# A change to a kernel

A Trainium2 kernel in Tile. Each change is traced through the code before it is run; then its result is given, and at the end why.

## The inputs

From the reference program:

~~~python
D_MODEL = 2048
BATCH = 1
SEQ = 256
DEPTH = 1
HEAD_DIM = 128
MOBA_HEADS = D_MODEL // (2 * HEAD_DIM)
MOBA_BLOCK = 256
MOBA_TOPK = 3
MOBA_Q_CHUNK = 64
DIFF_HEADS = D_MODEL // (4 * HEAD_DIM)
DIFF_V_DIM = 2 * HEAD_DIM
DIFF_Q_BLOCK = 128
ROT_DIM = HEAD_DIM // 4
ROPE_THETA = 500000.0
D_FF = 4 * D_MODEL
PLE_DIM = 256
NORM_EPS = 1e-6
MOBA_WIDTH = MOBA_HEADS * HEAD_DIM
DIFF_QK_WIDTH = DIFF_HEADS * 2 * HEAD_DIM
DIFF_V_WIDTH = DIFF_HEADS * DIFF_V_DIM
IN_WIDTH = 3 * MOBA_WIDTH + 2 * DIFF_QK_WIDTH + DIFF_V_WIDTH + 2 * D_MODEL
kernel_name = "hybrid_moba_diffattn_gated_block"
F32 = jnp.float32
_drawn_inputs = setup_inputs
def setup_inputs(seed: int = 0) -> dict:
    key = jax.random.key(seed)
    ks = jax.random.split(key, 24)
    n = lambda k_, shape, s: jax.random.normal(k_, shape, F32) * s
    gain = lambda k_, dim: 1.0 + 0.02 * jax.random.normal(k_, (DEPTH, dim), F32)
    return {
        "x": n(ks[0], (BATCH, SEQ, D_MODEL), 1.0),
        "p": n(ks[1], (DEPTH, BATCH, SEQ, PLE_DIM), 1.0),
        "w_in": n(ks[2], (DEPTH, D_MODEL, IN_WIDTH), D_MODEL ** -0.5),
        "w_br_moba": n(ks[3], (DEPTH, MOBA_WIDTH, D_MODEL), MOBA_WIDTH ** -0.5),
        "w_br_diff": n(ks[4], (DEPTH, DIFF_V_WIDTH, D_MODEL), DIFF_V_WIDTH ** -0.5),
        "w_out": n(ks[5], (DEPTH, D_MODEL, D_MODEL), D_MODEL ** -0.5),
        "lambda_q1": n(ks[6], (DEPTH, HEAD_DIM), 0.1),
        "lambda_k1": n(ks[7], (DEPTH, HEAD_DIM), 0.1),
        "lambda_q2": n(ks[8], (DEPTH, HEAD_DIM), 0.1),
        "lambda_k2": n(ks[9], (DEPTH, HEAD_DIM), 0.1),
        "diff_subln_g": gain(ks[10], DIFF_V_DIM),
        "g_mix_pre": gain(ks[11], D_MODEL),
        "g_mix_post": gain(ks[12], D_MODEL),
        "w_up": n(ks[13], (DEPTH, D_MODEL, D_FF), D_MODEL ** -0.5),
        "w_down": n(ks[14], (DEPTH, D_FF, D_MODEL), D_FF ** -0.5),
        "g_mlp_pre": gain(ks[15], D_MODEL),
        "g_mlp_post": gain(ks[16], D_MODEL),
        "w_ple_proj": n(ks[17], (DEPTH, PLE_DIM, D_MODEL), PLE_DIM ** -0.5),
        "w_ple_gate": n(ks[18], (DEPTH, D_MODEL, D_MODEL), D_MODEL ** -0.5),
        "g_ple_pre": gain(ks[19], D_MODEL),
        "g_ple_post": gain(ks[20], D_MODEL),
    }
def setup_inputs(seed=0):
    import zlib
    import numpy as np
    out = dict(_drawn_inputs(seed))
    spreads = {}
    factors = {'diff_subln_g': 4.232,
     'g_mix_post': 4.345,
     'g_mlp_pre': 13.602,
     'g_mlp_post': 19.779,
     'g_ple_pre': 34.001,
     'g_ple_post': 26.587}
    for name, (base, spread) in spreads.items():
        noise = np.random.default_rng([zlib.crc32(name.encode()), seed]).standard_normal(out[name].shape)
        drawn = base * np.exp(spread * noise) if base else spread * noise
        out[name] = __import__('jax').numpy.asarray(drawn.astype(out[name].dtype))
    for name, factor in factors.items():
        out[name] = (out[name] * factor).astype(out[name].dtype)
    return out
~~~

## The kernel

This version passes the check below.

~~~python
import math
from collections import deque
from contextlib import ExitStack
import numpy as np
import concourse.bass as bass
import concourse.tile as tile
from concourse import mybir
from concourse._compat import with_exitstack
F32 = mybir.dt.float32
F32R = mybir.dt.float32r
I32 = mybir.dt.int32
AF = mybir.ActivationFunctionType
ALU = mybir.AluOpType
AX = mybir.AxisListType
PSUM = bass.MemoryType.PSUM
P = 128
T = 256
D = 2048
NT = D // P
DFF = 8192
PLE = 256
HD = 128
ROT = 32
HALF = 16
THETA = 500000.0
EPS = 1e-6
CW = 512
KT = 2
LAMBDA_INIT = 0.8 - 0.6 * math.exp(-0.3 * 0)
SCALE = HD ** -0.5
NEG = -3.0e38
NB = 8
NRAW = 5
AHEAD = 6
TRAIL = 3
C_ID = 0
C_MASK = 128
C_COS = 384
C_SIN = 448
C_END = 512
def shape_constants():
    c = np.zeros((P, C_END), np.float32)
    c[:, C_ID:C_ID + P] = np.eye(P, dtype=np.float32)
    i = np.arange(P)
    c[:, C_MASK + P:C_MASK + 2 * P] = np.where(i[None, :] <= i[:, None], np.float32(0), np.float32(NEG))
    inv = np.float32(1.0) / np.power(np.float32(THETA), np.arange(HALF, dtype=np.float32) * np.float32(2.0) / np.float32(ROT))
    ang = np.arange(T, dtype=np.float32)[:, None] * inv.astype(np.float32)[None, :]
    cos, sin = np.cos(ang).astype(np.float32), np.sin(ang).astype(np.float32)
    for m in range(2):
        r = slice(m * P, (m + 1) * P)
        c[:, C_COS + m * ROT:C_COS + (m + 1) * ROT] = np.concatenate([cos[r], cos[r]], 1)
        c[:, C_SIN + m * ROT:C_SIN + (m + 1) * ROT] = np.concatenate([-sin[r], sin[r]], 1)
    return c
class Chunk:
    def __init__(self, w, kts, col, src, lead=0, trail=0):
        self.w, self.kts, self.col, self.src = w, kts, col, src
        self.post = self.hook = self.ahead = None
        self.script = {}
        self.fine = len(kts) == 2
        n = len(kts) // KT
        self.subs = [kts[i * KT:(i + 1) * KT] for i in range(n)]
        both = [(s, m) for s in range(lead, n - trail) for m in range(2)]
        self.order = [(s, 0) for s in range(lead)] + [(s, 1) for s in range(lead)] + both
        self.order += [(s, m) for m in range(2) for s in range(n - trail, n)]
@with_exitstack
def tile_hybrid_block(ctx: ExitStack, tc: tile.TileContext, a, out: bass.AP):
    nc = tc.nc
    pe, act, dve = nc.tensor, nc.scalar, nc.vector
    x_d = a["x"][0]
    p_d = a["p"][0, 0]
    w_in, w_bm, w_bd, w_out = a["w_in"][0], a["w_br_moba"][0], a["w_br_diff"][0], a["w_out"][0]
    w_up, w_down, w_pp, w_pg = a["w_up"][0], a["w_down"][0], a["w_ple_proj"][0], a["w_ple_gate"][0]
    cst = ctx.enter_context(tc.tile_pool(name="cst", bufs=1))
    wp = ctx.enter_context(tc.tile_pool(name="wp", bufs=1))
    tp = ctx.enter_context(tc.tile_pool(name="tp", bufs=1))
    sm = ctx.enter_context(tc.tile_pool(name="sm", bufs=4))
    ps = ctx.enter_context(tc.tile_pool(name="ps", bufs=1, space=PSUM))
    ctx.enter_context(tc.manual_schedule())
    def aux(name):
        return ps.tile([P, 512], F32, name=name, tag="aux", bufs=4)
    con = cst.tile([P, C_END], F32, name="con")
    ident = con[:, C_ID:C_ID + P]
    mask = con[:, C_MASK:C_MASK + 2 * P]
    gT = [cst.tile([P, NT], F32, name=f"gT{i}") for i in range(3)]
    gr = [cst.tile([NT, P], F32, name=f"gr{i}") for i in range(3)]
    lamv = cst.tile([P, 4, HD], F32, name="lamv")
    gsub = cst.tile([P, 2 * HD], F32, name="gsub")
    lam = cst.tile([P, 1], F32, name="lam")
    nc.sync.dma_start(con[:, 0:P], a["consts"][:, 0:P])
    nc.scalar.dma_start(gr[0], a["g_mix_pre"][0].rearrange("(k p) -> k p", p=P))
    def load_small():
        for i, g in ((1, "g_mlp_pre"), (2, "g_ple_pre")):
            nc.sync.dma_start(gr[i], a[g][0].rearrange("(k p) -> k p", p=P))
        nc.sync.dma_start(con[:, P:C_END], a["consts"][:, P:C_END])
        for i, n in enumerate(("lambda_q1", "lambda_k1", "lambda_q2", "lambda_k2")):
            nc.sync.dma_start(lamv[:, i, :], a[n][0:1, :].to_broadcast([P, HD]))
        nc.sync.dma_start(gsub, a["diff_subln_g"][0:1, :].to_broadcast([P, 2 * HD]))
    def setup_gain(i):
        g_ps = aux("g_ps")
        pe.transpose(g_ps[:, 0:NT], gr[i], ident[0:NT, 0:NT])
        dve.tensor_copy(gT[i], g_ps[:, 0:NT])
    def setup_lambda():
        lp = sm.tile([P, 2, HD], F32, name="lp", bufs=1)
        lv = lamv.rearrange("p (a b) d -> p a b d", b=2)
        dve.tensor_mul(lp, lv[:, :, 0, :], lv[:, :, 1, :])
        ls = sm.tile([P, 2], F32, name="ls", bufs=1)
        dve.tensor_reduce(ls, lp, AX.X, ALU.add)
        le = sm.tile([P, 2], F32, name="le", bufs=1)
        act.activation(le, ls, AF.Exp)
        nl = sm.tile([P, 1], F32, name="nl", bufs=1)
        dve.tensor_sub(nl, le[:, 1:2], le[:, 0:1])
        dve.tensor_scalar(lam, nl, -LAMBDA_INIT, None, op0=ALU.add)
        dve.tensor_scalar(gsub, gsub, 1.0 - LAMBDA_INIT, None, op0=ALU.mult)
    def rstd(ss, n, out_ap, tag, rest=None):
        w = ss.shape[-1]
        v = sm.tile([P, w], F32, name="v", tag=f"v{tag}", bufs=2)
        dve.tensor_scalar(v, ss, -0.5 / n, -0.5 * EPS if rest is None else rest, op0=ALU.mult, op1=ALU.add)
        y = sm.tile([P, w], F32, name="y", tag=f"y{tag}", bufs=2)
        dve.tensor_scalar(y.bitcast(I32), v.bitcast(I32), -0.5, 519526879.0, op0=ALU.mult, op1=ALU.add)
        t = sm.tile([P, w], F32, name="t", tag=f"t{tag}", bufs=2)
        for i in range(3):
            if w == 1:
                dve.tensor_scalar(t, v, y, y, op0=ALU.mult, op1=ALU.mult)
            else:
                dve.tensor_mul(t, y, y)
                dve.tensor_mul(t, t, v)
            dve.scalar_tensor_tensor(out_ap if i == 2 else y, t, 1.5, y, op0=ALU.add, op1=ALU.mult)
    class Tbuf:
        def __init__(self, tag, name):
            self.t = [tp.tile([P, 4, 2, T], F32R, name=f"{name}{i}", tag=tag, bufs=4) for i in range(4)]
            self.hi = [t[:, :, 0, :] for t in self.t]
            self.lo = [t[:, :, 1, :] for t in self.t]
        def get(self, kt, m):
            g, j = divmod(kt, 4)
            s = slice(m * P, (m + 1) * P)
            return self.hi[g][:, j, s], self.lo[g][:, j, s]
        def both(self, kt):
            return self.t[kt // 4][:, kt % 4].rearrange("p a t -> p (a t)")
    def split(hi, lo, src):
        act.activation(hi, src, AF.Copy)
        dve.tensor_sub(lo, src, hi.bitcast(F32))
    def turn(src):
        t_ps = aux("t_ps")
        for j in range(4):
            pe.transpose(t_ps[:, j * P:(j + 1) * P], src[:, j * P:(j + 1) * P], ident)
        return t_ps.rearrange("p (j t) -> p j t", j=4)
    def turned(t_ps, dst, kg, m, gain=None, js=range(4)):
        s = slice(m * P, (m + 1) * P)
        if gain is None:
            split(dst.hi[kg][:, :, s], dst.lo[kg][:, :, s], t_ps)
            return
        g = [gT[gain][:, 4 * kg + j:4 * kg + j + 1] for j in range(4)]
        for j in js:
            act.activation(dst.hi[kg][:, j, s], t_ps[:, j], AF.Copy, scale=g[j])
        for j in js:
            dve.scalar_tensor_tensor(dst.lo[kg][:, j, s], t_ps[:, j], g[j], dst.hi[kg][:, j, s].bitcast(F32),
                                     op0=ALU.mult, op1=ALU.subtract)
    chunks = []
    todo = []
    conv = {}
    state = {"load": 0, "head": 0, "conv": 0, "used": 0}
    tasks = deque()
    raws = {}
    def load(i, j=None):
        c, s = todo[i]
        kts = c.subs[s]
        n = len(kts)
        if i not in raws:
            raws[i] = wp.tile([P, KT, CW], F32, name="raw", tag="raw", bufs=NRAW)
        src = c.w[kts[0] * P:(kts[0] + n) * P, c.col:c.col + CW].rearrange("(k p) c -> p k c", p=P)
        k = slice(0, n) if j is None else slice(j, j + 1)
        nc.sync.dma_start(raws[i][:, k, :], src[:, k])
        state["load"] = max(state["load"], i + 1)
    def loads(i):
        while state["load"] <= i:
            load(state["load"])
    def head(i, cut=None):
        c, s = todo[i]
        n = len(c.subs[s])
        loads(i)
        if cut in (None, 0):
            hi = wp.tile([P, KT, CW], F32R, name="whi", tag="whi", bufs=NB)
            lo = wp.tile([P, KT, CW], F32R, name="wlo", tag="wlo", bufs=NB)
            conv[i] = (hi, lo, raws.pop(i), [slice(j, j + 1) for j in range(n)] if i < 2 else [slice(0, n)])
        hi, lo, raw, cuts = conv[i]
        for j in cuts if cut is None else cuts[cut:cut + 1]:
            act.activation(hi[:, j], raw[:, j], AF.Copy)
    def low(i, cut=None):
        hi, lo, raw, cuts = conv[i]
        for j in cuts if cut is None else cuts[cut:cut + 1]:
            dve.tensor_sub(lo[:, j], raw[:, j], hi[:, j].bitcast(F32))
        if cut in (None, len(cuts) - 1):
            conv[i] = (hi, lo)
    def heads(i):
        last = min(i, state["used"] + NB - 1, len(todo) - 1)
        while state["head"] <= last:
            head(state["head"])
            state["head"] += 1
    def ensure(i):
        last = min(i, state["used"] + NB - 1, len(todo) - 1)
        while state["conv"] <= last:
            heads(state["conv"])
            low(state["conv"])
            state["conv"] += 1
    def hd(c, s):
        assert c.base + s < state["used"] + NB and state["head"] == c.base + s
        heads(c.base + s)
    def lw(c, s):
        assert state["conv"] == c.base + s
        ensure(c.base + s)
    def tick():
        for t in list(tasks):
            if next(t, "end") == "end":
                tasks.remove(t)
    def finish(t):
        if t in tasks:
            for _ in t:
                pass
            tasks.remove(t)
    def start(t):
        tasks.append(t)
        return t
    def plan(cs):
        for c in cs:
            c.base = len(todo)
            todo.extend((c, s) for s in range(len(c.subs)))
    def run(c):
        n = len(c.subs)
        acc = [ps.tile([P, CW], F32, name=f"acc{m}", tag="acc", bufs=4) for m in range(2)]
        left = {s: 2 for s in range(n)}
        done = [0, 0]
        for s, m in c.order:
            i = c.base + s
            if c.hook:
                c.hook(s, m)
            ensure(i + (c.ahead(s, m) if c.ahead else AHEAD))
            hi, lo = conv[i]
            for j, kt in enumerate(c.subs[s]):
                ah, al = c.src.get(kt, m)
                first = done[m] == 0
                done[m] += 1
                last = done[m] == len(c.kts)
                pe.matmul(acc[m], lhsT=ah, rhs=hi[:, j, :], start=first, stop=False)
                pe.matmul(acc[m], lhsT=ah, rhs=lo[:, j, :], start=False, stop=False)
                pe.matmul(acc[m], lhsT=al, rhs=hi[:, j, :], start=False, stop=last)
            left[s] -= 1
            if left[s] == 0:
                del conv[i]
                state["used"] = max(state["used"], i + 1)
            if done[m] == len(c.kts) and c.post:
                c.post(m, acc[m])
            if m == 1 or left[s] or c.fine:
                tick()
            for f in c.script.get((s, m), ()):
                f()
    def run_t(c):
        n = len(c.subs)
        acc = [ps.tile([P, 2, T], F32, name=f"acct{q}", tag="acc", bufs=4) for q in range(4)]
        groups = [[0, 1]] + [[i] for i in range(2, n - 2)] + [[n - 2, n - 1]]
        for ss in groups:
            ensure(c.base + ss[0] + AHEAD)
            for q in range(4):
                ws = slice(q * P, (q + 1) * P)
                for s in ss:
                    hi, lo = conv[c.base + s]
                    for j, kt in enumerate(c.subs[s]):
                        mv = c.src.both(kt)
                        first, last = kt == c.kts[0], kt == c.kts[-1]
                        pe.matmul(acc[q].rearrange("p a t -> p (a t)"), lhsT=hi[:, j, ws], rhs=mv, start=first, stop=False)
                        pe.matmul(acc[q][:, 0], lhsT=lo[:, j, ws], rhs=mv[:, 0:T], start=False, stop=last)
                    if q == 3:
                        del conv[c.base + s]
                        state["used"] = c.base + s + 1
                if ss[-1] == n - 1:
                    c.post(q, acc[q])
            for s in ss:
                tick()
    ph1 = ctx.enter_context(ExitStack())
    gp = ph1.enter_context(tc.tile_pool(name="gp", bufs=1))
    ph2 = ph1.enter_context(ExitStack())
    at = ph2.enter_context(tc.tile_pool(name="at", bufs=1))
    uT = Tbuf("A", "u")
    oT = Tbuf("B", "o")
    x_sb = [gp.tile([P, 2, 2, CW], F32, name=f"x{i}", tag="xg", bufs=2) for i in range(2)]
    rs1 = cst.tile([P, 2], F32, name="rs1")
    qT, kT, V = {}, {}, {}
    def post_qk(u, store, name):
        st = at.tile([P, 2, CW], F32, name="st", tag="st", bufs=2)
        def rope():
            r = st.rearrange("p m (h d) -> p m h d", d=HD)
            t1 = at.tile([P, 2, 4, ROT], F32, name="t1", tag="t1", bufs=1)
            t2 = at.tile([P, 2, 4, ROT], F32, name="t2", tag="t2", bufs=1)
            cs = con[:, C_COS:C_COS + 2 * ROT].rearrange("p (m d) -> p m d", m=2).unsqueeze(2)
            sn = con[:, C_SIN:C_SIN + 2 * ROT].rearrange("p (m d) -> p m d", m=2).unsqueeze(2)
            dve.tensor_mul(t1, r[:, :, :, 0:ROT], cs.to_broadcast([P, 2, 4, ROT]))
            dve.tensor_mul(t2[:, :, :, 0:HALF], r[:, :, :, HALF:ROT], sn[:, :, :, 0:HALF].to_broadcast([P, 2, 4, HALF]))
            dve.tensor_mul(t2[:, :, :, HALF:ROT], r[:, :, :, 0:HALF], sn[:, :, :, HALF:ROT].to_broadcast([P, 2, 4, HALF]))
            dve.tensor_add(r[:, :, :, 0:ROT], t1, t2)
            for _ in range(7 if (u, name) == (0, "qT") else 2):
                yield
            dst = at.tile([P, 4, T], F32, name=name, tag=name, bufs=1)
            store[u] = dst
            for m in range(2):
                t_ps = aux("qk_ps")
                for h in range(4):
                    pe.transpose(t_ps[:, h * P:(h + 1) * P], st[:, m, h * HD:(h + 1) * HD], ident)
                yield
                act.activation(dst[:, :, m * P:(m + 1) * P], t_ps.rearrange("p (h t) -> p h t", h=4), AF.Copy)
        def post(m, acc):
            act.activation(st[:, m, :], acc, AF.Copy, scale=rs1[:, m:m + 1])
            if m == 1:
                start(rope())
        return post
    def post_v(u):
        V[u] = at.tile([P, 2, CW], F32, name="V", tag="V", bufs=1)
        def post(m, acc):
            act.activation(V[u][:, m, :], acc, AF.Copy, scale=rs1[:, m:m + 1])
            if m == 1:
                start(attention(u))
        return post
    def attention(u):
        diff = u >= 2
        for _ in range(3):
            yield
        q, k, v = qT[u], kT[u], V[u]
        sums = sm.tile([P, 3, 4], F32, name="sums", tag="sums", bufs=2)
        S = []
        for g in range(3):
            heads = range(4) if g == 0 else range(2 * g - 2, 2 * g)
            n, w = (4, P) if g == 0 else (2, T)
            m = min(g, 1)
            s_ps = aux("s_ps").rearrange("p (h k) -> p h k", h=n)
            for j, h in enumerate(heads):
                pe.matmul(s_ps[:, j, :], lhsT=q[:, h, m * P:(m + 1) * P], rhs=k[:, h, 0:w], start=True, stop=True)
            yield
            sb = at.tile([P, n, w], F32, name=f"S{g}", tag=f"S{g}", bufs=1)
            S.append(sb)
            dve.tensor_add(sb, s_ps, mask[:, T - w:T].unsqueeze(1).to_broadcast([P, n, w]))
            mx = sm.tile([P, 4], F32, name="mx", tag="mx", bufs=2)
            dve.tensor_reduce(mx[:, :n], sb, AX.X, ALU.max)
            nb = sm.tile([P, 4], F32, name="nb", tag="nb", bufs=2)
            dve.tensor_scalar(nb[:, :n], mx[:, :n], -SCALE, None, op0=ALU.mult)
            yield
            for j in range(n):
                act.activation(sb[:, j, :], sb[:, j, :], AF.Exp, bias=nb[:, j:j + 1], scale=SCALE,
                               accum_out=sums[:, g, j:j + 1])
                if j == n // 2 - 1:
                    yield
        yield
        rec = sm.tile([P, 3, 4], F32, name="rec", tag="rec", bufs=2)
        for g in range(3):
            n, w = (4, P) if g == 0 else (2, T)
            dve.reciprocal(rec[:, g, :n], sums[:, g, :n])
            if diff:
                dve.tensor_scalar(rec[:, g, 1:n:2], rec[:, g, 1:n:2], lam, None, op0=ALU.mult)
            dve.tensor_mul(S[g], S[g], rec[:, g, :n].unsqueeze(2).to_broadcast([P, n, w]))
            if diff:
                pr = S[g].rearrange("p (h c) k -> p h c k", c=2)
                dve.tensor_add(pr[:, :, 0, :], pr[:, :, 0, :], pr[:, :, 1, :])
            yield
        yield
        PT = at.tile([P, 4, 3, P], F32, name="PT", tag="PT", bufs=1)
        if diff:
            b0, b1 = aux("p_ps"), aux("p_ps")
            for h in range(2):
                pe.transpose(b0[:, h * P:(h + 1) * P], S[0][:, 2 * h, :], ident)
            for h in range(2):
                for kb in range(2):
                    pe.transpose(b1[:, (2 * h + kb) * P:(2 * h + kb + 1) * P], S[h + 1][:, 0, kb * P:(kb + 1) * P], ident)
            yield
            act.activation(PT[:, 0:2, 0, :], b0[:, 0:2 * P].rearrange("p (h t) -> p h t", h=2), AF.Copy)
            dve.tensor_copy(PT[:, 0:2, 1:3, :], b1.rearrange("p (h b t) -> p h b t", h=2, b=2))
        else:
            b0 = aux("p_ps")
            for h in range(4):
                pe.transpose(b0[:, h * P:(h + 1) * P], S[0][:, h, :], ident)
            yield
            act.activation(PT[:, :, 0, :], b0.rearrange("p (h t) -> p h t", h=4), AF.Copy)
            for g in (1, 2):
                b1 = aux("p_ps")
                for h in range(2):
                    for kb in range(2):
                        pe.transpose(b1[:, (2 * h + kb) * P:(2 * h + kb + 1) * P], S[g][:, h, kb * P:(kb + 1) * P], ident)
                yield
                dve.tensor_copy(PT[:, 2 * g - 2:2 * g, 1:3, :], b1.rearrange("p (h b t) -> p h b t", h=2, b=2))
        yield
        yield
        if not diff:
            for g in range(2):
                o_ps = aux("o_ps").rearrange("p (h t) -> p h t", h=2)
                for j in range(2):
                    h = 2 * g + j
                    pe.matmul(o_ps[:, j, :], lhsT=v[:, 0, h * HD:(h + 1) * HD],
                              rhs=PT[:, h, 0:2, :].rearrange("p b t -> p (b t)"), start=True, stop=False)
                    pe.matmul(o_ps[:, j, P:T], lhsT=v[:, 1, h * HD:(h + 1) * HD], rhs=PT[:, h, 2, :], start=False, stop=True)
                yield
                split(oT.hi[u][:, 2 * g:2 * g + 2, :], oT.lo[u][:, 2 * g:2 * g + 2, :], o_ps)
            return
        ssd = sm.tile([P, 4], F32, name="ssd", tag="ssd", bufs=1)
        o_ps = []
        ob = at.tile([P, 2, 2, T], F32, name="ob", tag="st", bufs=2)
        for m in range(2):
            o = aux("o_ps").rearrange("p (h d) -> p h d", h=2)
            o_ps.append(o)
            for h in range(2):
                vs = slice(h * T, (h + 1) * T)
                pe.matmul(o[:, h, :], lhsT=PT[:, h, m, :], rhs=v[:, 0, vs], start=True, stop=(m == 0))
                if m:
                    pe.matmul(o[:, h, :], lhsT=PT[:, h, 2, :], rhs=v[:, 1, vs], start=False, stop=True)
            yield
            for h in range(2):
                act.activation(ob[:, m, h, :], o[:, h, :], AF.Square, accum_out=ssd[:, 2 * m + h:2 * m + h + 1])
        yield
        rd = sm.tile([P, 4], F32, name="rd", tag="rd", bufs=1)
        rstd(ssd, 2 * HD, rd, "d")
        yield
        for m in range(2):
            for h in range(2):
                dve.scalar_tensor_tensor(ob[:, m, h, :], o_ps[m][:, h, :], rd[:, 2 * m + h:2 * m + h + 1], gsub,
                                         op0=ALU.mult, op1=ALU.mult)
        yield
        yield
        for m in range(2):
            t_ps = turn(ob[:, m].rearrange("p h d -> p (h d)"))
            yield
            turned(t_ps, oT, u, m)
    G = {}
    def post_gate(n, which, pool, early):
        if n not in G:
            G[n] = pool.tile([P, 2, 2, CW], F32, name="G", tag="xg", bufs=2)
        def post(m, acc):
            act.activation(G[n][:, which, m, :], acc, AF.Copy if early else AF.Sigmoid, scale=rs1[:, m:m + 1])
        return post
    mT = None
    at2 = None
    def post_branch(n, which):
        def post(m, acc):
            g = G[n][:, which, m, :]
            dve.tensor_mul(g, acc, g)
            if which == 1:
                dve.tensor_add(g, G[n][:, 0, m, :], g)
                if m == 1:
                    start(mix(n))
        return post
    def mix(n):
        for _ in range(3):
            yield
        for m in range(2):
            t_ps = turn(G[n][:, 1, m, :])
            yield
            turned(t_ps, mT, n, m)
    all_kt = list(range(NT))
    c_in = []
    seq = []
    for u in range(4):
        base = 0 if u < 2 else 3072
        off = (u % 2) * CW
        for j, kind in enumerate("qkv"):
            seq.append(("in", u, kind, base + j * 1024 + off))
    for tag, u, kind, col in seq:
        if kind == "v":
            pre_post = lambda u=u: post_v(u)
        else:
            pre_post = lambda u=u, kind=kind: post_qk(u, qT if kind == "q" else kT, kind + "T")
        c = Chunk(w_in, all_kt, col, uT)
        c.make = pre_post
        c_in.append(c)
    g_ch = {}
    for n in range(4):
        for wh in range(2):
            c = Chunk(w_in, all_kt, 6144 + 2048 * wh + n * CW, uT)
            c.make = lambda n=n, wh=wh: post_gate(n, wh, gp if n < 2 else at2, n < 2)
            g_ch[n, wh] = c
    br = {}
    for n in range(4):
        for wh in range(2):
            c = Chunk(w_bm if wh == 0 else w_bd, list(range(8)), n * CW, None)
            c.make = lambda n=n, wh=wh: post_branch(n, wh)
            br[n, wh] = c
    class Off:
        def __init__(self, t, o):
            self.t, self.o = t, o
        def get(self, kt, m):
            return self.t.get(kt + self.o, m)
    for n in range(4):
        br[n, 0].src = Off(oT, 0)
        br[n, 1].src = Off(oT, 8)
    order1 = c_in + [g_ch[n, wh] for n in range(4) for wh in range(2)] + [br[n, wh] for n in range(4) for wh in range(2)]
    o_ch = [Chunk(w_out, all_kt, n * CW, None, trail=TRAIL if n == 3 else 0) for n in range(4)]
    pp_ch = [Chunk(w_pp, [0, 1], n * CW, None) for n in range(4)]
    up_ch = [Chunk(w_up, all_kt, n * CW, None, lead=6 if n == 0 else 0) for n in range(16)]
    dn_ch = [[Chunk(w_down, [16 * g + k for k in range(NT)], n * CW, None,
                    trail=TRAIL if (g, n) == (3, 3) else 0) for n in range(4)] for g in range(4)]
    pg_ch = [Chunk(w_pg, all_kt, n * CW, None, lead=6 if n == 0 else 0) for n in range(4)]
    order2 = list(o_ch) + pp_ch[:2]
    for g in range(4):
        order2 += up_ch[4 * g:4 * g + 4] + dn_ch[g]
    order2 += pp_ch[2:] + pg_ch
    for c in (o_ch[3], dn_ch[3][3]):
        c.ahead = lambda s, m: 0 if s >= 8 - TRAIL and m else NB - 1
    for c in pp_ch:
        c.ahead = lambda s, m: 0
    for c in (up_ch[0], pg_ch[0]):
        c.ahead = lambda s, m: 0 if m == 0 and s < 6 else AHEAD
    plan(order1 + order2)
    ss1 = sm.tile([P, 2, 4], F32, name="ss1", bufs=1)
    def load_x(kg):
        nc.sync.dma_start(x_sb[kg // 2][:, kg % 2], x_d[:, kg * CW:(kg + 1) * CW].rearrange("(m p) c -> p m c", p=P))
    xt = {}
    def turn_x(kg):
        xt.update({mm: turn(x_sb[kg // 2][:, kg % 2, mm]) for mm in range(2)})
    def first(s, m):
        kg = (s + 1) // 2
        if s % 2 == 0:
            if m and kg < 2:
                load_x(kg + 2)
        elif kg < 4 and m == 0:
            for mm in range(2):
                turned(xt[mm], uT, kg, mm, 0)
        for k, mm in {3: ((0, m),), 5: ((1, m),), 6: ((2, m),), 7: ((3, 0), (3, 1)) if m == 0 else ()}.get(s, ()):
            junk = at.tile([P, CW], F32, name="junk", tag="t1", bufs=1)
            act.activation(junk, x_sb[k // 2][:, k % 2, mm], AF.Square, accum_out=ss1[:, mm, k:k + 1])
        if (s, m) == (5, 1):
            load_small()
        if (s, m) == (7, 0):
            ss1t = sm.tile([P, 2], F32, name="ss1t", bufs=1)
            dve.tensor_reduce(ss1t, ss1, AX.X, ALU.add)
            rstd(ss1t, D, rs1, "x")
    z = sm.tile([P, P], F32, name="z", tag="w2", bufs=4)
    dve.memset(z, 0.0)
    def warm(n, more=False):
        if not more:
            state["warm"] = aux("warm")
        w = state["warm"]
        for i in range(n):
            pe.matmul(w[:, 0:P], lhsT=z, rhs=z, start=True, stop=True)
    for j in range(2):
        nc.sync.dma_start(x_sb[0][:, 0, 0, j * 256:(j + 1) * 256], x_d[0:P, j * 256:(j + 1) * 256])
        load(0, j)
    nc.scalar.dma_start(x_sb[0][:, 0, 1], x_d[P:T, 0:CW])
    loads(2)
    load_x(1)
    warm(4)
    setup_gain(0)
    warm(3)
    t0 = aux("t_ps")
    xt[0] = t0.rearrange("p (j t) -> p j t", j=4)
    for j in range(2):
        for i in range(2 * j, 2 * j + 2):
            pe.transpose(t0[:, i * P:(i + 1) * P], x_sb[0][:, 0, 0, i * P:(i + 1) * P], ident)
        warm(1, j)
        head(0, j)
        low(0, j)
        turned(xt[0], uT, 0, 0, 0, range(2 * j, 2 * j + 2))
    xt[1] = turn(x_sb[0][:, 0, 1])
    turned(xt[1], uT, 0, 1, 0)
    state["head"] = state["conv"] = 1
    c_in[0].hook = first
    c_in[0].script = {(2 * g, 1): [lambda g=g: turn_x(g + 1)] for g in range(3)}
    c_in[0].ahead = lambda s, m: (2 * m, 2, 2, 2, 2, 2, 4, 5)[s]
    for c in order1:
        if c is g_ch[2, 0]:
            while tasks:
                tick()
            ph2.close()
            at2 = ph1.enter_context(tc.tile_pool(name="at2", bufs=1))
            for n in range(2):
                for wh in range(2):
                    act.activation(G[n][:, wh], G[n][:, wh], AF.Sigmoid)
        if c is br[0, 0]:
            mT = Tbuf("A", "m")
        c.post = c.make()
        run(c)
        if c is c_in[0]:
            setup_lambda()
            setup_gain(1)
            setup_gain(2)
    def settle(s, m):
        nonlocal b2, h, og, pTh, pTl
        if (s, m) != (4, 0):
            return
        while tasks:
            tick()
        ph1.close()
        b2 = ctx.enter_context(tc.tile_pool(name="b2", bufs=1))
        h = [b2.tile([P, D], F32, name=f"h{m}") for m in range(2)]
        og = [b2.tile([P, D], F32, name=f"og{m}", tag=f"og{m}", bufs=1) for m in range(2)]
        p_sb = sm.tile([P, 2, PLE], F32, name="p_sb", tag="w2", bufs=4)
        nc.sync.dma_start(p_sb, p_d.rearrange("(m p) c -> p m c", p=P))
        pTh = b2.tile([P, 2, T], F32R, name="pTh")
        pTl = b2.tile([P, 2, T], F32R, name="pTl")
        start(turn_p(p_sb))
        o_ch[0].post = post_out(0)
    def turn_p(p_sb):
        for _ in range(7):
            yield
        for i in range(2):
            nc.sync.dma_start(h[i], x_d[i * P:(i + 1) * P, :])
        p_ps = aux("pl_ps")
        for m in range(2):
            for j in range(2):
                pe.transpose(p_ps[:, (j * 2 + m) * P:(j * 2 + m + 1) * P], p_sb[:, m, j * P:(j + 1) * P], ident)
        yield
        split(pTh, pTl, p_ps.rearrange("p (j t) -> p j t", j=2))
    b2 = h = og = pTh = pTl = None
    def bcast(name, n):
        t = b2.tile([P, CW], F32, name="gb", tag="gb", bufs=2)
        nc.sync.dma_start(t, a[name][0:1, n * CW:(n + 1) * CW].to_broadcast([P, CW]))
        return t
    def newstat(name):
        return [sm.tile([P, 5], F32, name=f"{name}{m}", tag=f"{name}{m}", bufs=1) for m in range(2)]
    def sq_acc(src, dst):
        j = sm.tile([P, CW], F32, name="sq", tag="w2", bufs=4)
        act.activation(j[:, :src.shape[-1]], src, AF.Square, accum_out=dst)
    def rests(ss, k):
        out = []
        for m in range(2):
            t = sm.tile([P, 1], F32, name="tot", tag=f"tot{m}", bufs=1)
            dve.tensor_reduce(t, ss[m][:, 0:k], AX.X, ALU.add)
            dve.tensor_scalar(t, t, -0.5 / D, -0.5 * EPS, op0=ALU.mult, op1=ALU.add)
            out.append(t)
        return out
    def total_rstd(ss, m, rest, name):
        r = sm.tile([P, 1], F32, name=name, tag=f"{name}{m}", bufs=1)
        rstd(ss, D, r, "n", rest[m])
        return r
    class Boundary:
        def __init__(self, last, pps, nxt, ss, dst, gain, name):
            self.r, self.t_ps, self.ss, self.dst, self.gain, self.name = {}, {}, ss, dst, gain, name
            A, T, U = self.add, self.turn, self.turned
            H, L = (lambda s: lambda: hd(nxt, s)), (lambda s: lambda: lw(nxt, s))
            last.hook = self.before
            last.script = {(7, 1): [H(3)]}
            pps[0].script = {(0, 0): [T(0, 0)], (0, 1): [T(0, 1), U(0, 0), H(4), U(0, 1)]}
            pps[1].script = {(0, 0): [T(0, 2), L(3), A(1, 0), A(1, 1), U(0, 2)],
                             (0, 1): [T(0, 3), H(5), L(4), A(1, 2), A(1, 3), U(0, 3), L(5)]}
            nxt.script = {(2, 0): [T(1, 0)], (3, 0): [T(1, 1), U(1, 0)], (4, 0): [T(1, 2), U(1, 1)],
                          (5, 0): [T(1, 3), U(1, 2)], (0, 1): [U(1, 3)]}
        def before(self, s, m):
            if (s, m) == (2, 0):
                self.rest = rests(self.ss, 3)
        def done(self, m):
            self.r[m] = total_rstd(self.ss[m][:, 3:4], m, self.rest, self.name)
            if m == 0:
                for kg in range(4):
                    self.add(0, kg)()
        def add(self, m, kg):
            def f():
                s = slice(kg * CW, (kg + 1) * CW)
                dve.scalar_tensor_tensor(h[m][:, s], og[m][:, s], self.r[m], h[m][:, s], op0=ALU.mult, op1=ALU.add)
            return f
        def turn(self, m, kg):
            def f():
                self.t_ps[m, kg] = turn(h[m][:, kg * CW:(kg + 1) * CW])
            return f
        def turned(self, m, kg):
            return lambda: turned(self.t_ps.pop((m, kg)), self.dst, kg, m, self.gain)
    def rms_h(keep, name):
        sh = sm.tile([P, 2, 4], F32, name="sh", tag="sh", bufs=1)
        for m in range(2):
            for kg in range(4):
                j = sm.tile([P, CW], F32, name="sq", tag="w2", bufs=4)
                act.activation(j, h[m][:, kg * CW:(kg + 1) * CW], AF.Square, accum_out=sh[:, m, kg:kg + 1])
                if kg % 2:
                    yield
        t = sm.tile([P, 2], F32, name="tot2", tag="tot2", bufs=1)
        dve.tensor_reduce(t, sh, AX.X, ALU.add)
        r = sm.tile([P, 2], F32, name=name, tag=name, bufs=1)
        rstd(t, D, r, "n2")
        for m in range(2):
            keep[m] = r[:, m:m + 1]
    u2T = None
    rs2, rs3 = {}, {}
    ss_o = newstat("sso")
    def post_out(n):
        gb = bcast("g_mix_post", n)
        def post(m, acc):
            s = slice(n * CW, (n + 1) * CW)
            sq_acc(acc, ss_o[m][:, n:n + 1])
            dve.tensor_mul(og[m][:, s], acc, gb)
            if n == 3:
                bd.done(m)
        return post
    u2T = Tbuf("B", "u2")
    o_ch[0].hook = settle
    bd = Boundary(o_ch[3], pp_ch[:2], up_ch[0], ss_o, u2T, 1, "r2")
    for n, c in enumerate(o_ch):
        c.src = mT
        if n:
            c.post = post_out(n)
        run(c)
    class Pt:
        def get(self, kt, m):
            s = slice(m * P, (m + 1) * P)
            return pTh[:, kt, s], pTl[:, kt, s]
    E = {}
    def post_pp(n):
        pool, tag, bufs = (b2, "E", 2) if n < 2 else (tp, "A", 4)
        E[n] = pool.tile([P, 2, CW], F32, name="E", tag=tag, bufs=bufs)
        def post(m, acc):
            act.activation(E[n][:, m, :], acc, AF.Copy)
        return post
    def run_pp(n):
        c = pp_ch[n]
        c.src, c.post = Pt(), post_pp(n)
        run(c)
    run_pp(0)
    run_pp(1)
    hT = None
    def post_up(n):
        def post(m, acc):
            r = sm.tile([P, CW], F32, name="r", tag="w2", bufs=4)
            act.activation(r, acc, AF.Relu)
            dve.tensor_mul(r, r, r)
            start(up_turn(r, n, m))
        return post
    def up_turn(r, n, m):
        yield
        yield
        t_ps = turn(r)
        yield
        turned(t_ps, hT, n % 4, m)
    def post_up_t(n):
        def post(q, acc):
            if q % 2 == 0:
                post.r = sm.tile([P, 2, T], F32, name="r", tag="w2", bufs=4)
            r = post.r
            act.activation(r[:, q % 2], acc[:, 1], AF.Copy)
            dve.tensor_add(r[:, q % 2], acc[:, 0], r[:, q % 2])
            if q % 2:
                dve.scalar_tensor_tensor(r, r, 0.0, r, op0=ALU.max, op1=ALU.mult)
                split(hT.hi[n % 4][:, q - 1:q + 1], hT.lo[n % 4][:, q - 1:q + 1], r)
        return post
    sq2 = {}
    def square_rs2(m):
        sq2[m] = sm.tile([P, 1], F32, name="sq2", tag=f"sq2{m}", bufs=1)
        dve.tensor_mul(sq2[m], rs2[m], rs2[m])
    ss_f = newstat("ssf")
    def post_dn(g, n):
        gb = bcast("g_mlp_post", n) if g == 3 else None
        def post(m, acc):
            s = slice(n * CW, (n + 1) * CW)
            if g == 0:
                if n == 0:
                    square_rs2(m)
                act.activation(og[m][:, s], acc, AF.Copy, scale=sq2[m])
                return
            o = og[m][:, s] if g < 3 else sm.tile([P, CW], F32, name="of", tag="w2", bufs=4)
            dve.scalar_tensor_tensor(o, acc, sq2[m], og[m][:, s], op0=ALU.mult, op1=ALU.add)
            if g == 3:
                sq_acc(o, ss_f[m][:, n:n + 1])
                dve.tensor_mul(og[m][:, s], o, gb)
                if n == 3:
                    bd.done(m)
        return post
    def norm3():
        t = start(rms_h(rs3, "rs3"))
        pg_ch[0].hook = lambda s, m: finish(t) if (s, m) == (7, 0) else None
    u3T = None
    for g in range(4):
        hT = Tbuf("A", f"h{g}")
        for n in range(4):
            c = up_ch[4 * g + n]
            c.src = u2T
            if g == 0 and n == 0:
                c.post = post_up(n)
                run(c)
            else:
                if (g, n) == (0, 1):
                    start(rms_h(rs2, "rs2"))
                c.post = post_up_t(4 * g + n)
                run_t(c)
        if g == 3:
            u3T = Tbuf("B", "u3")
            bd = Boundary(dn_ch[3][3], pp_ch[2:], pg_ch[0], ss_f, u3T, 2, "r3")
            pg_ch[0].script[1, 1] = [norm3]
        for n in range(4):
            c = dn_ch[g][n]
            c.src = type("S", (), {"get": staticmethod(lambda kt, m, b=hT: b.get(kt % NT, m))})
            c.post = post_dn(g, n)
            run(c)
    run_pp(2)
    run_pp(3)
    ss_e = newstat("sse")
    rest_e = []
    def before_last(s, m):
        if (s, m) == (2, 0):
            rest_e.extend(rests(ss_e, 3))
    def post_pg(n, halves):
        gb = bcast("g_ple_post", n)
        def post(m, acc, k=0):
            w = acc.shape[-1]
            c = slice(k * w, (k + 1) * w)
            s = slice(n * CW + k * w, n * CW + (k + 1) * w)
            e = E[n][:, m, c]
            act.activation(og[m][:, s], acc, AF.Sigmoid, scale=rs3[m])
            dve.tensor_mul(e, e, og[m][:, s])
            sq_acc(e, ss_e[m][:, n + k:n + k + 1])
            dve.tensor_mul(og[m][:, s], e, gb[:, c])
            if halves and w < CW and k == 0:
                dve.scalar_tensor_tensor(rest_e[m], ss_e[m][:, n:n + 1], -0.5 / D, rest_e[m], op0=ALU.mult, op1=ALU.add)
            elif halves:
                r = total_rstd(ss_e[m][:, n + k:n + k + 1], m, rest_e, "re")
                for i, (a, b) in enumerate(((0, 512), (512, 1024), (1024, 1536), (1536, 1792), (1792, 2048))):
                    s = slice(a, b)
                    dve.scalar_tensor_tensor(og[m][:, s], og[m][:, s], r, h[m][:, s], op0=ALU.mult, op1=ALU.add)
                    (nc.scalar if m and i % 2 else nc.sync).dma_start(out[0, m * P:(m + 1) * P, s], og[m][:, s])
        return post
    def run_last(c):
        n = len(c.subs)
        acc = [ps.tile([P, CW], F32, name="acc0", tag="acc", bufs=4)]
        acc += [ps.tile([P, CW // 2], F32, name=f"acc1{k}", tag="acc", bufs=4) for k in range(2)]
        parts = [(0, 0, CW), (1, 0, CW // 2), (1, CW // 2, CW)]
        order = [(s, q) for s in range(2) for q in range(3)] + [(s, q) for q in range(3) for s in range(2, n)]
        for s, q in order:
            m, c0, c1 = parts[q]
            c.hook(s, q)
            ensure(c.base + n - 1)
            hi, lo = conv[c.base + s]
            for j, kt in enumerate(c.subs[s]):
                ah, al = c.src.get(kt, m)
                pe.matmul(acc[q], lhsT=ah, rhs=hi[:, j, c0:c1], start=kt == 0, stop=False)
                pe.matmul(acc[q], lhsT=ah, rhs=lo[:, j, c0:c1], start=False, stop=False)
                pe.matmul(acc[q], lhsT=al, rhs=hi[:, j, c0:c1], start=False, stop=kt == NT - 1)
            if q == 2:
                del conv[c.base + s]
                state["used"] = c.base + s + 1
            if s == n - 1:
                c.post(m, acc[q], max(q - 1, 0))
    for n, c in enumerate(pg_ch):
        c.src, c.post = u3T, post_pg(n, n == 3)
        if n < 3:
            run(c)
    c.hook = before_last
    run_last(c)
    while tasks:
        tick()
_INS = ["x", "p", "w_in", "w_br_moba", "w_br_diff", "w_out", "lambda_q1", "lambda_k1", "lambda_q2", "lambda_k2",
        "diff_subln_g", "g_mix_pre", "g_mix_post", "w_up", "w_down", "g_mlp_pre", "g_mlp_post", "w_ple_proj",
        "w_ple_gate", "g_ple_pre", "g_ple_post"]
def kernel(**inputs):
    import concourse.bacc as _bacc
    from concourse.bass_utils import run_bass_kernel_spmd as _run
    nc = _bacc.Bacc("TRN2", target_bir_lowering=False, num_devices=1, dynamic_dma_scratch_size=1024)
    arrays, aps = {}, {}
    given = {name: np.ascontiguousarray(inputs[name]) for name in _INS}
    given["consts"] = shape_constants()
    for name, v in given.items():
        arrays[f"in_{name}"] = v
        aps[name] = nc.dram_tensor(f"in_{name}", v.shape, mybir.dt.from_np(v.dtype), kind="ExternalInput").ap()
    out = nc.dram_tensor("out", (1, T, D), F32, kind="ExternalOutput").ap()
    with tile.TileContext(nc) as tc:
        tile_hybrid_block(tc, aps, out)
    r = _run(nc, [arrays], core_ids=[0])
    return r.results[0]["out"]
~~~

## The check

Each version is built for the chip and then run in the instruction-level simulator with its race detector on. The run must end, and the outputs must be finite and agree with the reference within bounds. A version can fail by a data race, a semaphore race, a deadlock, NaN or inf, wrong values, a read of memory that it has not written, or a refusal by the build. The simulator fills memory that was never written with NaN and refuses most reads of bytes that still belong to an earlier tile. Tile gives a tile its slot at its first write; tiles of one tag take their slots in the order in which the code first writes them, while other ready work may be reordered; a deadlock over slots is found when the kernel is built.

## Change 1, to the kernel above

~~~diff
--- before.py
+++ after.py
@@ -67,7 +67,6 @@
     nc = tc.nc
     pe, act, dve = nc.tensor, nc.scalar, nc.vector
     x_d = a["x"][0]
-    p_d = a["p"][0, 0]
     w_in, w_bm, w_bd, w_out = a["w_in"][0], a["w_br_moba"][0], a["w_br_diff"][0], a["w_out"][0]
     w_up, w_down, w_pp, w_pg = a["w_up"][0], a["w_down"][0], a["w_ple_proj"][0], a["w_ple_gate"][0]
     cst = ctx.enter_context(tc.tile_pool(name="cst", bufs=1))
@@ -81,24 +80,17 @@
     con = cst.tile([P, C_END], F32, name="con")
     ident = con[:, C_ID:C_ID + P]
     mask = con[:, C_MASK:C_MASK + 2 * P]
-    gT = [cst.tile([P, NT], F32, name=f"gT{i}") for i in range(3)]
-    gr = [cst.tile([NT, P], F32, name=f"gr{i}") for i in range(3)]
+    gall = cst.tile([P, 3, NT], F32, name="gT")
+    gT = [gall[:, i] for i in range(3)]
     lamv = cst.tile([P, 4, HD], F32, name="lamv")
     gsub = cst.tile([P, 2 * HD], F32, name="gsub")
     lam = cst.tile([P, 1], F32, name="lam")
-    nc.sync.dma_start(con[:, 0:P], a["consts"][:, 0:P])
-    nc.scalar.dma_start(gr[0], a["g_mix_pre"][0].rearrange("(k p) -> k p", p=P))
+    nc.scalar.dma_start(gall, a["gT"])
     def load_small():
-        for i, g in ((1, "g_mlp_pre"), (2, "g_ple_pre")):
-            nc.sync.dma_start(gr[i], a[g][0].rearrange("(k p) -> k p", p=P))
-        nc.sync.dma_start(con[:, P:C_END], a["consts"][:, P:C_END])
+        nc.sync.dma_start(con, a["consts"])
         for i, n in enumerate(("lambda_q1", "lambda_k1", "lambda_q2", "lambda_k2")):
             nc.sync.dma_start(lamv[:, i, :], a[n][0:1, :].to_broadcast([P, HD]))
         nc.sync.dma_start(gsub, a["diff_subln_g"][0:1, :].to_broadcast([P, 2 * HD]))
-    def setup_gain(i):
-        g_ps = aux("g_ps")
-        pe.transpose(g_ps[:, 0:NT], gr[i], ident[0:NT, 0:NT])
-        dve.tensor_copy(gT[i], g_ps[:, 0:NT])
     def setup_lambda():
         lp = sm.tile([P, 2, HD], F32, name="lp", bufs=1)
         lv = lamv.rearrange("p (a b) d -> p a b d", b=2)
@@ -281,7 +273,7 @@
     at = ph2.enter_context(tc.tile_pool(name="at", bufs=1))
     uT = Tbuf("A", "u")
     oT = Tbuf("B", "o")
-    x_sb = [gp.tile([P, 2, 2, CW], F32, name=f"x{i}", tag="xg", bufs=2) for i in range(2)]
+    x_sb = [gp.tile([P, 8, T], F32, name=f"x{i}", tag="xg", bufs=2) for i in range(2)]
     rs1 = cst.tile([P, 2], F32, name="rs1")
     qT, kT, V = {}, {}, {}
     def post_qk(u, store, name):
@@ -504,59 +496,61 @@
         c.ahead = lambda s, m: 0 if m == 0 and s < 6 else AHEAD
     plan(order1 + order2)
     ss1 = sm.tile([P, 2, 4], F32, name="ss1", bufs=1)
-    def load_x(kg):
-        nc.sync.dma_start(x_sb[kg // 2][:, kg % 2], x_d[:, kg * CW:(kg + 1) * CW].rearrange("(m p) c -> p m c", p=P))
-    xt = {}
-    def turn_x(kg):
-        xt.update({mm: turn(x_sb[kg // 2][:, kg % 2, mm]) for mm in range(2)})
+    def load_xT(a0, b0, eng=nc.sync):
+        eng.dma_start(x_sb[a0 // 8][:, a0 % 8:a0 % 8 + b0 - a0], a["xT"][:, a0:b0])
+    def scaled(*kts):
+        for kt in kts:
+            act.activation(uT.hi[kt // 4][:, kt % 4], x_sb[kt // 8][:, kt % 8], AF.Copy, scale=gT[0][:, kt:kt + 1])
+        for kt in kts:
+            dve.scalar_tensor_tensor(uT.lo[kt // 4][:, kt % 4], x_sb[kt // 8][:, kt % 8], gT[0][:, kt:kt + 1],
+                                     uT.hi[kt // 4][:, kt % 4].bitcast(F32), op0=ALU.mult, op1=ALU.subtract)
+    xs = {}
+    def load_xs(kg):
+        for m in range(2):
+            xs[kg, m] = sm.tile([P, CW], F32, name="xs", tag="w2", bufs=4)
+            nc.sync.dma_start(xs[kg, m], x_d[m * P:(m + 1) * P, kg * CW:(kg + 1) * CW])
+    def square_x(kg):
+        for m in range(2):
+            t = xs.pop((kg, m))
+            act.activation(t, t, AF.Square, accum_out=ss1[:, m, kg:kg + 1])
     def first(s, m):
-        kg = (s + 1) // 2
-        if s % 2 == 0:
-            if m and kg < 2:
-                load_x(kg + 2)
-        elif kg < 4 and m == 0:
-            for mm in range(2):
-                turned(xt[mm], uT, kg, mm, 0)
-        for k, mm in {3: ((0, m),), 5: ((1, m),), 6: ((2, m),), 7: ((3, 0), (3, 1)) if m == 0 else ()}.get(s, ()):
-            junk = at.tile([P, CW], F32, name="junk", tag="t1", bufs=1)
-            act.activation(junk, x_sb[k // 2][:, k % 2, mm], AF.Square, accum_out=ss1[:, mm, k:k + 1])
-        if (s, m) == (5, 1):
+        if m == 0:
+            if s + 2 < 8:
+                scaled(2 * s + 4, 2 * s + 5)
+            if s == 7:
+                square_x(3)
+                ss1t = sm.tile([P, 2], F32, name="ss1t", bufs=1)
+                dve.tensor_reduce(ss1t, ss1, AX.X, ALU.add)
+                rstd(ss1t, D, rs1, "x")
+            return
+        if s == 0:
+            load_xT(8, 12)
+            load_xT(12, 16)
+        if 1 <= s < 5:
+            load_xs(s - 1)
+        if 4 <= s < 7:
+            square_x(s - 4)
+        if s == 5:
             load_small()
-        if (s, m) == (7, 0):
-            ss1t = sm.tile([P, 2], F32, name="ss1t", bufs=1)
-            dve.tensor_reduce(ss1t, ss1, AX.X, ALU.add)
-            rstd(ss1t, D, rs1, "x")
-    z = sm.tile([P, P], F32, name="z", tag="w2", bufs=4)
+    z = sm.tile([P, P], F32, name="z", bufs=1)
     dve.memset(z, 0.0)
-    def warm(n, more=False):
-        if not more:
-            state["warm"] = aux("warm")
-        w = state["warm"]
-        for i in range(n):
-            pe.matmul(w[:, 0:P], lhsT=z, rhs=z, start=True, stop=True)
+    w = aux("warm")
     for j in range(2):
-        nc.sync.dma_start(x_sb[0][:, 0, 0, j * 256:(j + 1) * 256], x_d[0:P, j * 256:(j + 1) * 256])
         load(0, j)
-    nc.scalar.dma_start(x_sb[0][:, 0, 1], x_d[P:T, 0:CW])
+    load_xT(0, 2, nc.scalar)
+    load_xT(2, 4)
+    loads(1)
+    load_xT(4, 8)
     loads(2)
-    load_x(1)
-    warm(4)
-    setup_gain(0)
-    warm(3)
-    t0 = aux("t_ps")
-    xt[0] = t0.rearrange("p (j t) -> p j t", j=4)
+    for i in range(10):
+        pe.matmul(w[:, 0:P], lhsT=z, rhs=z, start=True, stop=True)
+    scaled(0, 1)
     for j in range(2):
-        for i in range(2 * j, 2 * j + 2):
-            pe.transpose(t0[:, i * P:(i + 1) * P], x_sb[0][:, 0, 0, i * P:(i + 1) * P], ident)
-        warm(1, j)
         head(0, j)
         low(0, j)
-        turned(xt[0], uT, 0, 0, 0, range(2 * j, 2 * j + 2))
-    xt[1] = turn(x_sb[0][:, 0, 1])
-    turned(xt[1], uT, 0, 1, 0)
+    scaled(2, 3)
     state["head"] = state["conv"] = 1
     c_in[0].hook = first
-    c_in[0].script = {(2 * g, 1): [lambda g=g: turn_x(g + 1)] for g in range(3)}
     c_in[0].ahead = lambda s, m: (2 * m, 2, 2, 2, 2, 2, 4, 5)[s]
     for c in order1:
         if c is g_ch[2, 0]:
@@ -573,8 +567,6 @@
         run(c)
         if c is c_in[0]:
             setup_lambda()
-            setup_gain(1)
-            setup_gain(2)
     def settle(s, m):
         nonlocal b2, h, og, pTh, pTl
         if (s, m) != (4, 0):
@@ -585,8 +577,8 @@
         b2 = ctx.enter_context(tc.tile_pool(name="b2", bufs=1))
         h = [b2.tile([P, D], F32, name=f"h{m}") for m in range(2)]
         og = [b2.tile([P, D], F32, name=f"og{m}", tag=f"og{m}", bufs=1) for m in range(2)]
-        p_sb = sm.tile([P, 2, PLE], F32, name="p_sb", tag="w2", bufs=4)
-        nc.sync.dma_start(p_sb, p_d.rearrange("(m p) c -> p m c", p=P))
+        p_sb = sm.tile([P, 2, T], F32, name="p_sb", tag="w2", bufs=4)
+        nc.sync.dma_start(p_sb, a["pT"])
         pTh = b2.tile([P, 2, T], F32R, name="pTh")
         pTl = b2.tile([P, 2, T], F32R, name="pTl")
         start(turn_p(p_sb))
@@ -596,12 +588,7 @@
             yield
         for i in range(2):
             nc.sync.dma_start(h[i], x_d[i * P:(i + 1) * P, :])
-        p_ps = aux("pl_ps")
-        for m in range(2):
-            for j in range(2):
-                pe.transpose(p_ps[:, (j * 2 + m) * P:(j * 2 + m + 1) * P], p_sb[:, m, j * P:(j + 1) * P], ident)
-        yield
-        split(pTh, pTl, p_ps.rearrange("p (j t) -> p j t", j=2))
+        split(pTh, pTl, p_sb)
     b2 = h = og = pTh = pTl = None
     def bcast(name, n):
         t = b2.tile([P, CW], F32, name="gb", tag="gb", bufs=2)
@@ -633,7 +620,7 @@
             last.script = {(7, 1): [H(3)]}
             pps[0].script = {(0, 0): [T(0, 0)], (0, 1): [T(0, 1), U(0, 0), H(4), U(0, 1)]}
             pps[1].script = {(0, 0): [T(0, 2), L(3), A(1, 0), A(1, 1), U(0, 2)],
-                             (0, 1): [T(0, 3), H(5), L(4), A(1, 2), A(1, 3), U(0, 3), L(5)]}
+                             (0, 1): [T(0, 3), H(5), L(4), L(5), A(1, 2), A(1, 3), U(0, 3)]}
             nxt.script = {(2, 0): [T(1, 0)], (3, 0): [T(1, 1), U(1, 0)], (4, 0): [T(1, 2), U(1, 1)],
                           (5, 0): [T(1, 3), U(1, 2)], (0, 1): [U(1, 3)]}
         def before(self, s, m):
@@ -835,9 +822,10 @@
     run_last(c)
     while tasks:
         tick()
-_INS = ["x", "p", "w_in", "w_br_moba", "w_br_diff", "w_out", "lambda_q1", "lambda_k1", "lambda_q2", "lambda_k2",
-        "diff_subln_g", "g_mix_pre", "g_mix_post", "w_up", "w_down", "g_mlp_pre", "g_mlp_post", "w_ple_proj",
-        "w_ple_gate", "g_ple_pre", "g_ple_post"]
+_INS = ["x", "w_in", "w_br_moba", "w_br_diff", "w_out", "lambda_q1", "lambda_k1", "lambda_q2", "lambda_k2",
+        "diff_subln_g", "g_mix_post", "w_up", "w_down", "g_mlp_post", "w_ple_proj", "w_ple_gate", "g_ple_post"]
+def by_partition(v):
+    return np.ascontiguousarray(v.reshape(-1, P, v.shape[-1]).transpose(1, 0, 2))
 def kernel(**inputs):
     import concourse.bacc as _bacc
     from concourse.bass_utils import run_bass_kernel_spmd as _run
@@ -845,6 +833,10 @@
     arrays, aps = {}, {}
     given = {name: np.ascontiguousarray(inputs[name]) for name in _INS}
     given["consts"] = shape_constants()
+    given["xT"] = by_partition(inputs["x"][0].T)
+    given["pT"] = by_partition(inputs["p"][0, 0].T)
+    given["gT"] = np.ascontiguousarray(
+        np.stack([inputs[g][0].reshape(NT, P).T for g in ("g_mix_pre", "g_mlp_pre", "g_ple_pre")], 1))
     for name, v in given.items():
         arrays[f"in_{name}"] = v
         aps[name] = nc.dram_tensor(f"in_{name}", v.shape, mybir.dt.from_np(v.dtype), kind="ExternalInput").ap()
~~~

### Trace

1. The diff, hunk by hunk.
- `p_d` goes. `gall` [P,3,NT] replaces three `gT` tiles, and the `gr` tiles and the two early loads go. One scalar-queue DMA fills `gall`.
- `load_small` now loads all of `con`. `setup_gain` goes.
- `x_sb` becomes two tiles [P,8,T], tag "xg", bufs 2.
- `load_x`, `turn_x` and the old `first` give way to `load_xT`, `scaled`, `load_xs`, `square_x` and a new `first`. `xs` tiles use tag "w2" (4 slots) and `z` gets its own tag. The warm-up uses one "aux" tile.
- The `setup_gain(1)` and `setup_gain(2)` calls go.
- `p_sb` is [P,2,T] from `pT`, and `turn_p` splits it directly.
- In `Boundary`, L(5) moves ahead of the A(1,2) and A(1,3) additions.
- Host side: `xT`, `pT` and `gT` are built, and five inputs go.

2. Host layouts. `inputs["x"][0].T` is (2048,256). `by_partition` gives (128,16,256), so [p,kt,t] is feature kt*128+p at token t. That is what `uT.hi[kt//4][:, kt%4]` needs. `pT` is (128,2,256) and `Pt.get` reads `pTh[:, kt, s]`, which agrees. `np.stack` of three (128,16) arrays on axis 1 gives (128,3,16), equal to `gall`. The removed inputs are no longer read under their old names: the remaining `bcast` names are all post gains, and `lambda_*` and `diff_subln_g` are still in `_INS`.

3. Is `ident` read before `con` is loaded? `load_small` runs at (5,1) of the first chunk. The early transposes are gone, and the warm matmuls use `z`, written by `dve.memset(z, 0.0)`. The first use of `ident` is in `rope`, which `post` starts at m == 1 after (7,1). `cos` and `sin` are also first read there. `con` is written earlier in program order, so Tile orders the reads.

4. Is every part of `uT` written before its matmul? `scaled(0,1)` and `scaled(2,3)` precede the run. At (s,0), s = 0 writes 4,5; s = 2 writes 8,9; s = 5 writes 14,15. Sub s reads kt 2s and 2s+1, so the writes lead by two subs. `x_sb[0]` is loaded as 0:2, 2:4 and 4:8 before the run. `x_sb[1]` gets 8:12 and 12:16 at (0,1), ahead of the first read at (2,0). The `scaled` operands are SBUF to SBUF with a [P,1] scale, and ScalarE and VectorE both accept that.

5. Space. `x_sb` is 8*256*4 = 8192 bytes per tile, as before. `p_sb` is 2048 bytes, the size of a w2 slot. `z` adds 512 bytes, while the three `gr` tiles release 1536, since a tile on few partitions still reserves its bytes on all. `junk` goes, so "t1" shrinks. No growth.

6. The "w2" slots under `xs`. The tag has 4 slots, and eight `xs` tiles pass through it. The trips of `first` with m == 1 are:
- (1,1): `load_xs(0)` takes slots 0 and 1.
- (2,1): `load_xs(1)` takes slots 2 and 3.
- (3,1): `load_xs(2)` needs two slots, and none is free. The last access of the kg = 0 tiles is `square_x(0)`.
- (4,1): `if 1 <= s < 5` issues `load_xs(3)`, then `if 4 <= s < 7` issues `square_x(0)`.

So the DMA of `xs[2,0]` stands in the code before the read that frees its slot. Is that only a stall, or a cycle?

7. What lies between (3,1) and `square_x(0)`? `run` calls the hook and then `ensure(i + c.ahead(s, m))`, with ahead `(2 * m, 2, 2, 2, 2, 2, 4, 5)`.
- (0,0) ensures sub 0, (0,1) ensures sub 2, (1,0) ensures sub 3, (2,0) ensures sub 4, (3,0) ensures sub 5.
- (3,1): the hook issues the `xs` 2 loads on `nc.sync`; `ensure(5)` has nothing left to do.
- (4,0): `scaled(12, 13)`, whose input was requested at (0,1), then `ensure(6)`. The cap is `used + NB - 1` = 4 + 7 = 11, so sub 6 goes through. `head(6)` calls `loads(6)`, and `state["load"]` is 6, so `load(6)` is issued here on `nc.sync`. Then comes `act.activation(hi[:, j], raw[:, j], AF.Copy)` on `raw` 6.
- (4,1): `square_x(0)` on ScalarE.

8. The cycle with queues in code order. The sync queue holds the `xs[2,0]` DMA, then `load(6)`. ScalarE holds `head(6)`, then `square_x(0)`. The `xs[2,0]` DMA waits for the slot freed by `square_x(0)`. That activation is behind `head(6)`, because the Trainium skill's PSUM page calls the ScalarE queue strict FIFO. `head(6)` waits for `load(6)`, which is behind the `xs[2,0]` DMA on the issuing sequencer; the skill's DMA page says semaphore waits are made on that sequencer before dispatch. The ring closes: xs[2,0], square_x(0), head(6), load(6), xs[2,0].

9. Can reordering open it? `load(6)` is of tag "raw", has a free slot (raws 0 to 5 are mostly converted) and does not depend on `xs`. A scheduler free to place ready work ahead of a DMA that waits for a slot would issue `load(6)` first, and the ring would open. The kernel, however, enters `tc.manual_schedule()`, whose body is not printed. Its name, and the cap `state["used"] + NB - 1` in `heads` and `ensure`, which keeps every weight tile's first write after the release of its slot in code order, point to code order being kept. This is an inference and leaves real doubt.

10. Is `raw` 6 perhaps already loaded? Before the run `loads(2)` brings `state["load"]` to 3. Otherwise only `head` calls `loads`, one sub at a time, so `load(6)` does first occur at (4,0). The question of an earlier load closes on `loads(i)` in `head`.

11. Remaining places. `act.activation(t, t, AF.Square, ...)` works in place, and its result is never read. All eight `ss1` columns are written by (7,0) before the reduction. `p_sb` holds one w2 slot for seven ticks, beside short-lived `sq` tiles in the other three. For the moved L(5), `lw` asserts `state["conv"] == c.base + s`, and L(4) just before makes it base + 5. The cap is `used + 7` with `used` = nxt.base after `pp_ch[1]`, so the low parts go through. The PSUM "aux" use falls.

12. Weighing. Values, layouts, first writes and space close. One fault remains: `load_xs(2)` stands in front of `load(6)` on the sync queue, while the squares that free its slots stand behind `head(6)` on ScalarE. If the manual schedule keeps code order, the ring is certain on every run, and the build's slot check would be the first to meet it. If ready loads may pass a blocked one, the version passes. The forecast is a deadlock over the "w2" slots.

Verdict before the run: it deadlocks (chance of passing: 39 in 100).

### Result

The version deadlocked.

~~~text
DeadlockException: Deadlock detected!
Tile xs_232 (needed by I-233, InstDMACopy from kernel.py::511) is waiting for a slot of tag 'w2' of pool 'sm' (bufs=4); all of that tag's slots are held by xs_180, xs_182, xs_206, xs_208.
If the tiles on a line above must be live at the same time, raise bufs= for their tag or give some of them another tag.
  line 844, in kernel: with tile.TileContext(nc) as tc:
~~~

## Trying a fix

Steps 6 to 8 found this. The message's `xs_232`, needed by I-233, is the first tile of `load_xs(2)`; `xs_180`, `xs_182`, `xs_206`, `xs_208` are the kg 0 and 1 pairs. The repair must issue `square_x(0)` before that load, at (3,1).

~~~diff
--- before.py
+++ after.py
@@ -527,8 +527,8 @@
             load_xT(8, 12)
             load_xT(12, 16)
+        if 3 <= s < 6:
+            square_x(s - 3)
         if 1 <= s < 5:
             load_xs(s - 1)
-        if 4 <= s < 7:
-            square_x(s - 4)
         if s == 5:
             load_small()
~~~

The squares of kg 0, 1, 2 now fall at (3,1), (4,1), (5,1), and kg 3 stays at (7,0). `load_xs(2)` and `load_xs(3)` each follow the squares that free two of the four w2 slots, and those squares need only earlier loads. All eight `ss1` columns still precede the reduction, and no bytes are added. The remaining risk is a fault elsewhere in the large change that this one hid. Chance of passing: 88 in 100.

The patched version passed the check.

The run confirms that putting the squares ahead of the loads removes the deadlock and that no second fault failed the check; the patched version was not run on a chip. It cures the fault, and gives up one sub-chunk of lead between load and square for groups 0 to 2. "must issue `square_x(0)` before that load, at (3,1)" is too narrow: moving `load_xs(2)` behind `square_x(0)` at (4,1), with `load_xs(3)` moved behind `square_x(1)` at (5,1), also gives that order.

## Why change 1 failed

The rule, from the check's account of slots and the order of the code: while all slots of its tag are held, a tile's first write must not be ordered ahead of the accesses that free its slot where those accesses stand behind work that needs something kept behind that write. Before the change the squares read `x_sb`, whose two tiles had a slot each, and their `junk` tile was written by ScalarE itself, so no load waited on a square. The ring through the queues stays likely, since the message lists no queue order.

On a chip. The build stops while the instructions are being ordered, so no program exists and nothing reaches a chip.

The trace in hindsight. The forecast was right, and steps 6 to 8 hold on recount.

Step 1 is false in "five inputs go": `_INS` falls from 21 to 17 names, so four go: `p`, `g_mix_pre`, `g_mlp_pre` and `g_ple_pre`. Nothing later rests on that count.

Step 9 rested on the unprinted body of `tc.manual_schedule()`. The result settles its doubt: no ready load passed the blocked DMA so as to open the cycle. The trace named no second fault, and the patched version showed none.

To carry over. When loads are moved onto a tag with few slots under a manual schedule, list by hand each first write and each last read in code order, and and check that the read freeing a slot is issued before the DMA that reuses it. Where it is issued later, look for a cycle: the build deadlocks if that read stands behind work that needs another load kept behind the waiting DMA.
